# A change to a kernel

A Trainium2 kernel in Tile. Each change is traced through the code before it is run; then its result is given, and at the end why.

## The inputs

From the reference program:

~~~python
D_MODEL = 2048
BATCH = 1
SEQ = 256
DEPTH = 2
CHUNK = 64
Q_BLOCK = 128
N_MIXERS = 2
CONV_WIDTH = 31
N_HEADS = 16
QK_NOPE_DIM = 128
QK_ROPE_DIM = 64
V_HEAD_DIM = 128
Q_LORA_RANK = 512
KV_LORA_RANK = 512
D_FF = 4 * D_MODEL
ROPE_THETA = 10000.0
NORM_EPS = 1e-6
LN_EPS = 1e-5
N_CONV_LAYERS = (DEPTH + 1) // 2
N_MLA_LAYERS = DEPTH // 2
kernel_name = "hybrid_conformer_conv_mla_sqrelu_trunk"
_drawn_inputs = setup_inputs
def setup_inputs(seed: int = 0) -> dict:
    key = jax.random.key(seed)
    ks = iter(jax.random.split(key, 32))
    f32 = jnp.float32
    def dense(shape, fan_in):
        return jax.random.normal(next(ks), shape, f32) * (fan_in ** -0.5)
    def gain(shape):
        return 1.0 + 0.02 * jax.random.normal(next(ks), shape, f32)
    def bias(shape):
        return 0.02 * jax.random.normal(next(ks), shape, f32)
    Nc, Nm, D = N_CONV_LAYERS, N_MLA_LAYERS, D_MODEL
    x = jax.random.normal(next(ks), (BATCH, SEQ, D), f32)
    positions = jnp.broadcast_to(jnp.arange(SEQ, dtype=jnp.int32)[None, :], (BATCH, SEQ))
    return {
        "x": x,
        "positions": positions,
        "norm_mixer_g": gain((DEPTH, D)),
        "norm_mlp_g": gain((DEPTH, D)),
        "conv_w_pw1": dense((Nc, D, 2 * D), D),
        "conv_b_pw1": bias((Nc, 2 * D)),
        "conv_w_dw": dense((Nc, CONV_WIDTH, D), CONV_WIDTH),
        "conv_b_dw": bias((Nc, D)),
        "conv_ln_g": gain((Nc, D)),
        "conv_ln_b": bias((Nc, D)),
        "conv_w_pw2": dense((Nc, D, D), D),
        "conv_b_pw2": bias((Nc, D)),
        "mla_w_in": dense((Nm, D, Q_LORA_RANK + KV_LORA_RANK + QK_ROPE_DIM), D),
        "mla_q_norm_g": gain((Nm, Q_LORA_RANK)),
        "mla_kv_norm_g": gain((Nm, KV_LORA_RANK)),
        "mla_w_q_up": dense((Nm, Q_LORA_RANK, N_HEADS * (QK_NOPE_DIM + QK_ROPE_DIM)), Q_LORA_RANK),
        "mla_w_kv_up": dense((Nm, KV_LORA_RANK, N_HEADS * (QK_NOPE_DIM + V_HEAD_DIM)), KV_LORA_RANK),
        "mla_w_o": dense((Nm, N_HEADS * V_HEAD_DIM, D), N_HEADS * V_HEAD_DIM),
        "mlp_w1": dense((DEPTH, D, D_FF), D),
        "mlp_w2": dense((DEPTH, D_FF, D), D_FF),
        "final_norm_g": gain((D,)),
    }
def setup_inputs(seed=0):
    import zlib
    import numpy as np
    out = dict(_drawn_inputs(seed))
    spreads = {}
    factors = {'norm_mixer_g': 4.019,
     'conv_b_pw1': 4.105,
     'conv_ln_g': 3.94,
     'conv_ln_b': 4.626,
     'conv_b_pw2': 2.671,
     'mla_q_norm_g': 8.0,
     'mla_kv_norm_g': 8.0,
     'final_norm_g': 2.905}
    for name, (base, spread) in spreads.items():
        noise = np.random.default_rng([zlib.crc32(name.encode()), seed]).standard_normal(out[name].shape)
        drawn = base * np.exp(spread * noise) if base else spread * noise
        out[name] = __import__('jax').numpy.asarray(drawn.astype(out[name].dtype))
    for name, factor in factors.items():
        out[name] = (out[name] * factor).astype(out[name].dtype)
    return out
~~~

## The kernel

This version passes the check below. Parts that the changes do not touch are left out, as marked.

~~~python
import math
from contextlib import ExitStack
from fractions import Fraction
import concourse.bass as bass
import concourse.tile as tile
from concourse import mybir
from concourse._compat import with_exitstack
from concourse.masks import make_identity
F32 = mybir.dt.float32
F32R = mybir.dt.float32r
BF16 = mybir.dt.bfloat16
I32 = mybir.dt.int32
AF = mybir.ActivationFunctionType
ALU = mybir.AluOpType
AX = mybir.AxisListType
P = 128
D = 2048
KC = D // P
T = 2
S = T * P
FF = 4 * D
NB = 512
NNB = D // NB
W = 31
PAD = W - 1
H = 16
DN = 128
DR = 64
DV = 128
QR = 512
KR = 512
CHUNK = 64
PARTS = 4
PAD_CONST = 24
PAD_VECS = 16
PAD_SMALL = 8
PAD_RIGHT = 40
PAD_XT = 16
PAD_ASIDE = 16
PAD_KV = 48
PAD_STATS = 48
# ... lines 42 to 55 stand in the diff
LAST_ORDER = ((range(8), range(8)),) * 2
N_S, N_U, N_T = 9, 3, 3
REST_TURN = 3
N_WARM = 14
N_WARM_LN = (4, 20, 6)
TOKENS_AT = 3
EPS = 1e-6
LN_EPS = 1e-5
SCALE = (DN + DR) ** -0.5
NEG = -1.0e30
TWO_PI = 2.0 * math.pi
def two_pi_parts(n, bits=6):
    rest = Fraction("6.283185307179586476925286766559005768394338798750")
    parts, lsb = [], Fraction(1, 8)
    for _ in range(n):
        q = (rest // lsb) * lsb
        parts.append(float(q))
        rest -= q
        lsb /= 1 << bits
    return parts
PI_PARTS = two_pi_parts(9)
@with_exitstack
def trunk_kernel(
    ctx: ExitStack,
    tc: tile.TileContext,
    x: bass.AP,
    positions: bass.AP,
    norm_mixer_g: bass.AP,
    norm_mlp_g: bass.AP,
    conv_w_pw1: bass.AP,
    conv_b_pw1: bass.AP,
    conv_w_dw: bass.AP,
    conv_b_dw: bass.AP,
    conv_ln_g: bass.AP,
    conv_ln_b: bass.AP,
    conv_w_pw2: bass.AP,
    conv_b_pw2: bass.AP,
    mla_w_in: bass.AP,
    mla_q_norm_g: bass.AP,
    mla_kv_norm_g: bass.AP,
    mla_w_q_up: bass.AP,
    mla_w_kv_up: bass.AP,
    mla_w_o: bass.AP,
    mlp_w1: bass.AP,
    mlp_w2: bass.AP,
    final_norm_g: bass.AP,
    inv_freq: bass.AP,
    out: bass.AP,
):
    nc = tc.nc
    PSUM = bass.MemoryType.PSUM
    const = ctx.enter_context(tc.tile_pool(name="const", bufs=1))
    main = ctx.enter_context(tc.tile_pool(name="main", bufs=1))
    wpool = ctx.enter_context(tc.tile_pool(name="wpool", bufs=2))
    small = ctx.enter_context(tc.tile_pool(name="small", bufs=1))
    psum, psum_cx = {}, [ExitStack()]
    def repool(name, **banks):
        psum_cx[0].close()
        psum_cx[0] = ExitStack()
        psum.clear()
        for kind, n in banks.items():
            psum[kind] = psum_cx[0].enter_context(tc.tile_pool(name=kind + name, bufs=n, space=PSUM, reuse_waits="tile"))
    ctx.callback(lambda: psum_cx[0].close())
    const.tile([P, PAD_CONST], F32, name="pad_const")
    small.tile([P, PAD_SMALL], F32, tag="pad_small", name="pad_small", bufs=1)
    edge = ctx.enter_context(tc.tile_pool(name="edge", bufs=1, side="right"))
    pad_right = edge.tile([P, PAD_RIGHT], F32, name="pad_right")
    nc.gpsimd.memset(pad_right, 0.0)
    uid = [0]
    def nm(s):
        uid[0] += 1
        return f"{s}_{uid[0]}"
    def acc_tile():
        return psum["acc"].tile([P, NB], F32, tag="acc", name=nm("acc"))
    def tr_tile():
        return psum["tr"].tile([P, NB], F32, tag="tr", name=nm("tr")) if "tr" in psum else acc_tile()
    def load(srcs, nj, pool=None):
        shape = [P, nj, sum(src.shape[-1] for src in srcs)]
        if pool is None:
            raw = wpool.tile(shape, F32, tag="raw", name=nm("raw"), bufs=3)
# ... lines 136 to 142 left out
    def split_half(raw, h, eng):
        _, nj, cols = raw.shape
        js = slice(h * nj // 2, (h + 1) * nj // 2)
        hi = wpool.tile([P, nj // 2, cols], F32R, tag="hi", name=nm("hi"), bufs=WB)
        lo = wpool.tile([P, nj // 2, cols], F32R, tag="lo", name=nm("lo"), bufs=WB)
        nc.scalar.activation(hi, raw[:, js, :], AF.Copy)
# ... lines 149 to 167 left out
    def hi_part(ps, hi, scale=1.0):
        nc.scalar.activation(hi, ps, AF.Copy, scale=scale)
    def lo_part(ps, hi, lo, scale=None):
        if scale is None:
            nc.vector.tensor_tensor(lo, ps, hi.bitcast(F32), op=ALU.subtract)
        else:
            nc.vector.scalar_tensor_tensor(
                out=lo, in0=ps, scalar=scale, in1=hi.bitcast(F32), op0=ALU.mult, op1=ALU.subtract
# ... lines 176 to 255 left out
    def open_xt(name, pad=0):
        pool = right_pool(name, 1)
        xt[:] = [
            pool.tile([P, KC // NNB, 2 * S], F32R, name=nm("xt")) for _ in range(NNB)
# ... lines 260 to 268 left out
    def residual_stage(last, gain, r_scale=None):
        ssq = small.tile([P, T, NNB], F32, tag="ssq", name=nm("ssq"), bufs=2) if last else None
        def add(n, ps, t):
            sl = slice(n * NB, (n + 1) * NB)
# ... lines 273 to 279 left out
        def prepare(n, only=None):
            sl = slice(n * NB, (n + 1) * NB)
            if last:
# ... lines 283 to 285 left out
                for t in range(T) if only is None else [only]:
                    nc.scalar.activation(spare[-1](), xs[:, t, sl], AF.Square, accum_out=ssq[:, t, n : n + 1])
        return ssq, add, prepare
    def product_A(w, k_lo, nk, hi, lo, add, prepare, blocks=range(NNB), due=(), finish=None, before=None):
        due = list(due)
        for n in blocks:
# ... lines 292 to 298 left out
            for u in range(nk // 4):
                wjs.append(load_split([rows(w, k_lo + 4 * u, 4, n * NB, NB)], 4))
# ... lines 301 to 316 left out
            else:
                for t in range(T):
                    add(n, ps, t)
                due.append(n)
# ... lines 321 to 328 left out
        def __init__(self, prep, run, after=(), now=None):
# ... lines 330 to 334 left out
    def split_into(parts, src):
        nc.scalar.activation(parts[0], src, AF.Copy)
# ... lines 337 to 376 left out
    def mlp(layer, ssq, next_gain, finish=None, before=None, last_w1=None):
# ... lines 378 to 386 left out
        def up_units(hs, q, p, extra):
            held = {}
            def up_unit(b):
# ... lines 390 to 392 left out
                def chunk(h):
# ... lines 394 to 396 left out
                    def run(parts):
                        if not ps:
                            ps.append(acc_tile()[:, :S])
# ... lines 400 to 410 left out
                    def out():
# ... lines 412 to 414 left out
                        if n == 0:
                            nc.scalar.activation(aside, xh(0).bitcast(F32), AF.Copy)
# ... lines 417 to 424 left out
            def square():
                n_s[0] += 1
                v = held["u"]
                if early_s:
                    held["f"] = f = f_tile()
                    open_f.append(f)
                    nc.scalar.activation(f[:, 0:4, :].rearrange("p (b t) n -> p b (t n)", b=2), v, AF.Square)
                    held["src"], shape = f[:, 1:8, :], [P, 7, P]
                else:
                    nc.scalar.activation(v, v, AF.Square)
                    held["src"], shape = v, [P, 2, S]
                held["hl"] = [mp.tile(shape, F32R, tag="s" + c, name=nm("s" + c), bufs=N_S) for c in "hl"]
            def forms():
                if early_s:
                    f = held["f"]
                    nc.vector.tensor_tensor(
                        f[:, 4:6, :], f[:, 0:1, :].broadcast_to([P, 2, P]), f[:, 1:3, :], op=ALU.subtract
# ... lines 442 to 453 left out
        def down_units(hs, q, n2, held, final):
# ... lines 455 to 460 left out
            if last and not made_stage:
                made_stage.append(residual_stage(True, next_gain, r2))
# ... lines 463 to 467 left out
            tail = last and n2 == NNB // 2 - 1 and finish is not None
            kept, kept_uv = [], []
            def xs_add(n, src, t):
                sl = slice(n * NB, (n + 1) * NB)
# ... lines 472 to 525 left out
            def plain_unit(p):
                def chunk(k):
# ... lines 528 to 530 left out
                    def run(parts):
                        if tail and p >= NPAIR - 3:
                            if k == 0:
                                kept.append((p, parts))
# ... lines 535 to 540 left out
                    if p == NPAIR - 2 and last and n2 == NNB // 2 - 1:
# ... lines 542 to 546 left out
            def seven_unit(p, src):
# ... lines 548 to 557 left out
                def close_one():
                    while open_f:
                        todo.pop(0)()
                    kept_uv.append(mp.tile([P, 2, NB], F32, tag="W", name=nm("W"), bufs=1))
                    nc.scalar.activation(kept_uv[0][:, 0, :], banks["P1"], AF.Copy)
# ... lines 563 to 574 left out
                def place():
                    tt.append(mp.tile([P, 2, NB], F32, tag="T", name=nm("T"), bufs=N_T))
                    nc.gpsimd.dma_start(tt[0], src[:, 0:1, :].broadcast_to([P, 2, NB]))
                def join():
                    nc.gpsimd.dma_start(tt[0], src[:, 1:3, :], accum_op=ALU.add)
                places.append(place)
                joins.append(join)
                def one(raw, parts):
                    if closing:
                        sums_left.append(n2)
                    parts["one"] = hi_lo(1)
                    tt.append(mp.tile([P, 2, NB], F32, tag="V", name=nm("V"), bufs=1))
# ... lines 587 to 614 left out
            for p in order:
# ... lines 616 to 623 left out
                made.append(unit)
            return made
        with ExitStack() as cx:
            mp = cx.enter_context(tc.tile_pool(name=f"mp{layer}", bufs=1, reuse_waits="tile"))
# ... lines 628 to 631 left out
            spare.append(lambda: mp.tile([P, 2, NB], F32, tag="W", name=nm("W"), bufs=1)[:, 0, :])
            def norm():
                r = rms_rstd(ssq, NNB, D, "n")
# ... lines 635 to 665 left out
    with ExitStack() as cx:
        cv = cx.enter_context(tc.tile_pool(name="cv", bufs=1, reuse_waits="tile"))
        cv2 = cx.enter_context(tc.tile_pool(name="cv2", bufs=2, reuse_waits="tile"))
        squares_to = cv.tile([P, NB], F32, name="squares_to")
        spare.append(lambda: squares_to)
# ... lines 671 to 683 left out
        cn = cv.tile([P, T, D], F32, tag="tok", name="cn")
# ... lines 685 to 687 left out
        stats = cv.tile([P, T, KC // 2, 6], F32, name="stats")
# ... lines 689 to 697 left out
            elif n < NU + KC // 2:
                raws[n] = load([rows(conv_w_pw2[0], 2 * (n - NU), 2, 0, 2 * NB)], 2)
        def conv_half(n, h):
            if n < NU + KC // 2:
                wjs[n, h] = split_half(raws[n], h, nc.gpsimd if 0 < n + h and (n, h) < (NU + 1, 1) else nc.vector)
        def conv_split(n):
            conv_half(n, 0)
            conv_half(n, 1)
        def conv_w(n, j):
            half = raws[n].shape[1] // 2
            hi, lo = wjs[n, j // half]
            return hi[:, j % half, :], lo[:, j % half, :]
        def conv_mm(c, k0, nk=4):
            for k in range(k0, k0 + nk):
                wh, wl = conv_w(UC * c + k // 8, k % 8)
                for b in range(2):
                    bs = slice(b * P, (b + 1) * P)
                    o = pss[c][b][:, :S]
                    nc.tensor.matmul(o, wh[:, bs], xh(k), start=k == 0, stop=False)
                    nc.tensor.matmul(o, wh[:, bs], xl(k), start=False, stop=False)
                    nc.tensor.matmul(o, wl[:, bs], xh(k), start=False, stop=k == KC - 1)
        pss, ubs, pcs, cas, cts, sides, left = {}, {}, {}, {}, {}, {}, {}
        rest = lambda c: LAST_REST[c - KC + 3] if c > KC - 4 else REST[min(c, 2)]
        n_side = lambda c: LAST_SIDE[c - KC + 3] if c > KC - 4 else SIDE
        tap = lambda c, w: w_dw[:, w * KC + c : w * KC + c + 1]
        def sum_tile():
            return psum["sum"].tile([P, NB], F32, tag="sum", name=nm("sum"))
        def ca_part(c):
            if c // 2 not in cas:
                cas[c // 2] = cv2.tile([P, 2 * S], F32, tag="ca", name=nm("ca"))
            return cas[c // 2][:, c % 2 * S : (c % 2 + 1) * S]
        def glu(c):
            ub = ubs[c] = cv2.tile([P, PAD + S], F32, tag="ub", name=nm("ub"), bufs=3)
            (nc.vector if c == KC - 1 else nc.gpsimd).memset(ub[:, 0:PAD], 0.0)
            sg = cv2.tile([P, S], F32, tag="sg", name=nm("sg"), bufs=1)
            va, ga = pss.pop(c)
            nc.scalar.activation(sg, ga[:, :S], AF.Sigmoid, bias=b_pw1[:, KC + c : KC + c + 1])
            if c == KC - 1:
                nc.vector.scalar_tensor_tensor(
                    out=ub[:, PAD:], in0=va[:, :S], scalar=b_pw1[:, c : c + 1], in1=sg, op0=ALU.add, op1=ALU.mult
                )
            else:
                vb = cv2.tile([P, S], F32, tag="vb", name=nm("vb"), bufs=1)
                nc.scalar.activation(vb, va[:, :S], AF.Identity, bias=b_pw1[:, c : c + 1])
                nc.gpsimd.tensor_tensor(ub[:, PAD:], vb, sg, op=ALU.mult)
        def product(c, w):
            pr = cv2.tile([P, S], F32, tag="tp", name=nm("tp"), bufs=sum(LAST_SIDE))
            nc.scalar.activation(pr, ubs[c][:, w : w + S], AF.Copy, scale=tap(c, w))
            return pr
        def diag(c, w):
            if c == KC - 2:
                t, j = divmod(w - W + BUT_ONE_PE, 4)
                dg = cn[:, t, (KC - 4 + j) * P : (KC - 3 + j) * P]
            else:
                dg = cv2.tile([P, P], F32, tag="dg", name=nm("dg"), bufs=LAST_PE)
            nc.scalar.activation(dg, ident, AF.Copy, scale=tap(c, w))
            return dg
        dgs, last_sum, turns = [], [], {}
        but_one, but_one_sum = [], []
        def last_products(w0, w1):
            for w in range(w0, w1):
                nc.tensor.matmul(
                    last_sum[0], dgs[w], ubs[KC - 1][:, w : w + S], start=w == 0, stop=w == LAST_PE - 1
                )
        def but_one_products():
            but_one_sum.append(acc_tile()[:, :S])
            for i, dg in enumerate(but_one):
                w = W - BUT_ONE_PE + i
                nc.tensor.matmul(
                    but_one_sum[0], dg, ubs[KC - 2][:, w : w + S], start=i == 0, stop=i == BUT_ONE_PE - 1
                )
        def start_sum(c):
            w = 0
            if c < KC - 1:
                pcs[c] = sum_tile()[:, :S]
                nc.scalar.activation(
                    pcs[c], ubs[c][:, 0:S], AF.Identity, bias=b_dw[:, c : c + 1], scale=tap(c, 0)
                )
                w = 1
            else:
# ... lines 778 to 784 stand in the diff
            left[c] = list(range(w + n, W - BUT_ONE_PE if c == KC - 2 else W))
            left[c].insert(min(JOIN, len(left[c]) - 1), None)
        def side_sum(c):
            ps = sides[c]
            step = 1
            while step < len(ps):
                for i in range(0, len(ps) - step, 2 * step):
                    nc.gpsimd.tensor_tensor(ps[i], ps[i], ps[i + step], op=ALU.add)
                step *= 2
        def dve_tap(c):
            w = left[c].pop(0)
            out = pcs[c]
            if w is None:
                nc.vector.tensor_tensor(out, out, sides[c][0], op=ALU.add)
                return
            if c == KC - 1 and w == LAST_PE + n_side(c):
                nc.vector.tensor_scalar(
                    out, ubs[c][:, w : w + S], scalar1=tap(c, w), scalar2=b_dw[:, c : c + 1],
                    op0=ALU.mult, op1=ALU.add,
                )
                return
            if not left[c]:
                if c >= KC - 2:
                    half = cv2.tile([P, S], F32, tag="half", name=nm("half"), bufs=1)
                    nc.vector.scalar_tensor_tensor(
                        out=half, in0=ubs[c][:, w : w + S], scalar=tap(c, w), in1=out, op0=ALU.mult, op1=ALU.add
                    )
                    nc.vector.tensor_tensor(ca_part(c), (last_sum if c == KC - 1 else but_one_sum)[0], half, op=ALU.add)
                    return
                out = ca_part(c)
            nc.vector.scalar_tensor_tensor(
                out=out, in0=ubs[c][:, w : w + S], scalar=tap(c, w), in1=pcs[c], op0=ALU.mult, op1=ALU.add
            )
        def dve_taps(c, fill):
            n, last = 0, turns.get("last")
            lead = 0 if c in (0, KC - 1) else LEAD
            while sum(len(v) for v in left.values()) > rest(c):
                ready = [k for k in sorted(left) if left[k] and (k < c or n >= lead)]
                if not ready:
                    break
                if ready[-1] == KC - 1 and len(left[KC - 1]) == 1 and len(ready) > 1:
                    ready.pop()
                k = next((k for k in ready[:2] if k != last), None)
                if fill and (k is None or n >= FILL_AT[c == KC - 1]):
                    fill.pop(0)()
                if k is None:
                    k = ready[0]
                if c == KC - 1 and k == c and len(left[c]) == 1:
# ... lines 833 to 841 stand in the diff
                last = turns["last"] = k
                n += 1
            while fill:
                fill.pop(0)()
        def to_tokens(c):
            if c % 2 == 0:
                cts[c // 2] = acc_tile() if c == KC - 2 else tr_tile()
            ct = cts[c // 2]
            for t in range(T):
                q = 2 * t + c % 2
                nc.tensor.transpose(
# ... lines 853 to 869 stand in the diff
        for i in range(4):
            w_rows.append(cv.tile([P, P], F32, tag="stage", name=nm("stage"), bufs=6))
            taps = conv_w_dw[0].rearrange("w (c p) -> (w c) p", p=P)[i * NW : (i + 1) * NW, :]
            nc.sync.dma_start(w_rows[i][:NW, :], taps)
        conv_load(2)
        vecs2_rows = stage_rows(cv, vec_rows2, nc.sync)
# ... lines 876 to 881 stand in the diff
            ms0 = cv.tile([P, T], F32, name="ms0")
            for h in range(2):
                hs = slice(h * D // 2, (h + 1) * D // 2)
                nc.scalar.activation(xn[:, 1, hs], xs[:, 1, hs], AF.Square, accum_out=xsq[:, h : h + 1])
            for n in range(NNB):
                nc.vector.bn_stats(xst[:, n, :], xs[:, 0, n * NB : (n + 1) * NB])
            turn((vecs, vecs_cv), vecs_rows)
            keep_warm(xs[:, 1, D - P :], N_WARM)
            nc.vector.bn_aggr(xmv, xst.rearrange("p a b -> p (a b)"))
            nc.vector.tensor_tensor(ms0[:, 0:1], xmv[:, 0:1], xmv[:, 0:1], op=ALU.mult)
            nc.vector.tensor_tensor(ms0[:, 0:1], ms0[:, 0:1], xmv[:, 1:2], op=ALU.add)
            nc.vector.tensor_scalar(
                ms0[:, 1:2], xsq[:, 0:1], scalar1=xsq[:, 1:2], scalar2=1.0 / D, op0=ALU.add, op1=ALU.mult
            )
            r0 = rsqrt(ms0, T, EPS, "n")
            def norm0(n):
                for t in range(T):
                    nc.vector.tensor_scalar(
                        xn[:, t, n * NB : (n + 1) * NB], xs[:, t, n * NB : (n + 1) * NB],
                        scalar1=r0[:, t : t + 1], scalar2=None, op0=ALU.mult,
                    )
            def turn0(n):
                for j in range(2):
                    pt = acc_tile() if n == 2 else sum_tile() if n == 1 or j == 1 else None
                    to_T(xn, 4 * n + 2 * j, xh, xl, g_mix[0], pt)
            for n in range(NNB):
                norm0(n)
            conv_half(0, 0)
            turn0(0)
            conv_half(0, 1)
            conv_load(3)
            turn0(1)
            pss[0] = [acc_tile() for _ in range(2)]
            conv_half(1, 0)
            turn0(2)
            conv_half(1, 1)
            conv_mm(0, 0)
            turn0(3)
            conv_mm(0, 4)
            conv_load(4)
            turn((vecs2_cv, vecs2), vecs2_rows)
            conv_mm(0, 8)
            pt = tr_tile()
            for i in range(4):
                nc.tensor.transpose(pt[:, i * NW : (i + 1) * NW], w_rows[i][:NW, :], ident[:NW, :NW])
            nc.vector.tensor_copy(w_dw, pt[:, : 4 * NW])
            conv_split(2)
            conv_mm(0, 12)
            for c in range(1, KC + 1):
                n = UC * c
# ... lines 932 to 940 stand in the diff
                    conv_half(n + 1, 0)
                start_sum(c - 1)
                if c < KC:
                    conv_half(n + 1, 1)
                    dve_taps(c - 1, fill)
                    conv_load(n + 4)
                    side_sum(c - 1)
                    conv_mm(c, 0, 8)
                    if c < KC - 1:
                        conv_half(n + 2, 0)
                        conv_half(n + 2, 1)
                else:
                    side_sum(c - 1)
                    conv_half(n, 0)
                    conv_half(n, 1)
                    conv_half(n + 1, 0)
                    warm(AF.Sqrt)
                    dve_taps(c - 1, fill)
                    conv_load(n + 4)
                for f in copies:
                    f()
                if c < KC:
                    conv_mm(c, 8)
                    if c > KC - 4:
                        dgs.extend(diag(KC - 1, w) for w in range(len(dgs), min(len(dgs) + 8, LAST_PE)))
                    if c == KC - 1:
                        but_one.extend(diag(KC - 2, w) for w in range(W - BUT_ONE_PE, W))
                    if c > 2:
                        to_tokens(c - 3)
# ... lines 970 to 977 stand in the diff
                nc.vector.bn_aggr(mv[:, t, :], stats[:, t, :, :].rearrange("p a b -> p (a b)"))
            rl = rsqrt(mv[:, :, 1], T, LN_EPS, "n")
            warm(AF.Silu)
            repool("m", acc=8)
            ps2 = [[acc_tile() for _ in range(T)] for _ in range(2)]
            def ln_norm(jj):
                ks = slice(2 * jj * P, (2 * jj + 2) * P)
                for t in range(T):
                    nc.vector.tensor_scalar(
                        cn[:, t, ks], cn[:, t, ks], scalar1=mv[:, t, 0:1], scalar2=rl[:, t : t + 1],
                        op0=ALU.subtract, op1=ALU.mult,
                    )
            def ln_swish(jj):
                pt = tr_tile()
                for j in range(2):
                    k = 2 * jj + j
                    for t in range(T):
                        nc.tensor.transpose(
                            pt[:, j * S + t * P : j * S + (t + 1) * P], cn[:, t, k * P : (k + 1) * P], ident
                        )
                sp = pt.rearrange("p (j n) -> p j n", j=2)
                for ks in ((0, 1), (1, 2)) if jj == 0 else ((0, 2),):
                    for j in range(*ks):
                        k = 2 * jj + j
                        nc.scalar.activation(
                            sp[:, j, :], sp[:, j, :], AF.Silu, bias=ln_b[:, k : k + 1], scale=ln_g[:, k : k + 1]
                        )
                    js, ks = slice(*ks), slice(2 * jj + ks[0], 2 * jj + ks[1])
                    nc.scalar.activation(sh[:, ks, :], sp[:, js, :], AF.Copy)
                    nc.vector.tensor_tensor(sl_[:, ks, :], sp[:, js, :], sh[:, ks, :].bitcast(F32), op=ALU.subtract)
            sh_kt = lambda k, t: sh[:, k, t * P : (t + 1) * P]
            sl_kt = lambda k, t: sl_[:, k, t * P : (t + 1) * P]
            NP = KC // 2
            for jj in range(3):
                ln_norm(jj)
            for jj in range(2):
                ln_swish(jj)
            keep_warm(ident, N_WARM_LN[2])
            for m in range(NP):
                if m + 3 < NP:
                    ln_norm(m + 3)
                if 0 < m < NP - 2:
                    ln_swish(m + 2)
                for j in range(2):
                    if m == 0 and j == 1:
                        ln_swish(2)
                    k = 2 * m + j
                    wh, wl = conv_w(NU + m, j)
                    for b in range(2):
                        bs = slice(b * NB, (b + 1) * NB)
                        for t in range(T):
                            mm3(ps2[b][t], sh_kt(k, t), sl_kt(k, t), wh[:, bs], wl[:, bs], k == 0, k == KC - 1)
                    if m == 0 and j == 0:
                        conv_half(NU + 1, 1)
                conv_split(NU + m + 2)
                conv_load(NU + m + 5)
                t, i = divmod(m, NNB)
                sl = slice(i * NB, (i + 1) * NB)
                nc.vector.tensor_tensor(xs[:, t, sl], xs[:, t, sl], b2[:, sl], op=ALU.add)
        open_xt("xt0", PAD_XT)
        ssq, add, prepare = residual_stage(True, g_mlp[0])
        for b in range(2):
            for t in range(T):
                add(b, ps2[b], t)
        product_A(conv_w_pw2[0], 0, KC, sh_kt, sl_kt, add, prepare, range(2, NNB), range(2))
    HR = DR // 2
    with tc.tile_pool(name="rt", bufs=1, reuse_waits="tile") as rt:
        pos_i = rt.tile([P, T], I32, name="pos_i")
        nc.scalar.dma_start(pos_i, positions[0].rearrange("(t p) -> p t", p=P))
        pos = rt.tile([P, T], F32, name="pos")
        nc.vector.tensor_copy(pos, pos_i)
        fr = rt.tile([P, HR], F32, name="fr")
        nc.scalar.dma_start(fr, inv_freq[0:1, :].partition_broadcast(P))
        an = rt.tile([P, T, HR], F32, name="an")
        for t in range(T):
            nc.vector.tensor_scalar(an[:, t, :], fr, scalar1=pos[:, t : t + 1], scalar2=None, op0=ALU.mult)
        MAGIC = 1.5 * 2.0**23
        BIG = 2048.0
        k1 = rt.tile([P, T, HR], F32, name="k1")
        k2 = rt.tile([P, T, HR], F32, name="k2")
# ... lines 1058 to 1094 left out
    with ExitStack() as cx:
# ... lines 1096 to 1098 left out
        spare.append(lambda: scratch)
        def rope(dst, src, t, nh, eng):
            a, b = src[:, :, 0:HR], src[:, :, HR:DR]
            cb = cos[:, t : t + 1, :].broadcast_to([P, nh, HR])
            sb = sin[:, t : t + 1, :].broadcast_to([P, nh, HR])
# ... lines 1104 to 1117 left out
        def unit(key, srcs, shape):
            pieces[key] = len(units)
            units.append((srcs, shape))
# ... lines 1121 to 1127 left out
        def q_units(g):
            hs = slice(g * HG, (g + 1) * HG)
# ... lines 1130 to 1162 left out
        def start_unit(key, h):
            n = pieces[key]
            pending.append((n + LOOK, h))
# ... lines 1166 to 1184 left out
        for t in range(T):
            row = slice(DR + t * (P - DR) // 2, DR + t * (P - DR) // 2 + 1)
            nc.vector.memset(mk[row, (t + 1) * P - CHUNK : (t + 1) * P], NEG)
            nc.vector.memset(mq[row, t * P : t * P + CHUNK], 1.0)
        nc.scalar.activation(kpB[DR:, :], mk[DR:, :], AF.Copy)
        for i in range(2):
            for j in range(HG):
                nc.scalar.activation(qpB[i][DR:, j, :], mq[DR:, :], AF.Copy)
# ... lines 1193 to 1197 left out
        def squares(src, dim):
            sq = small.tile([P, T, 1], F32, tag="sq", name=nm("sq"))
            for t in range(T):
                nc.scalar.activation(scratch, src[:, t, :dim], AF.Square, accum_out=sq[:, t, :])
# ... lines 1202 to 1215 left out
        def kv_piece(g, i, c):
# ... lines 1217 to 1223 left out
            if c < 2:
                o = po[:, :S]
                ns = slice(c * (DN + DV), c * (DN + DV) + DN)
# ... lines 1227 to 1232 left out
            else:
                t = c - 2
                ts = slice(t * P, (t + 1) * P)
# ... lines 1236 to 1240 left out
        def qn_piece(g, i):
# ... lines 1242 to 1247 left out
            ns = slice(i * DN, (i + 1) * DN)
# ... lines 1249 to 1254 left out
        def qp_piece(g, t):
# ... lines 1256 to 1258 left out
            ts = slice(t * P, (t + 1) * P)
# ... lines 1260 to 1263 left out
            nc.scalar.activation(qr, o.rearrange("p (h n) -> p h n", h=HG), AF.Copy)
# ... lines 1265 to 1267 left out
            later.append([4 if g == 0 else 3, lambda: qp_parts(qp, hl)])
# ... lines 1269 to 1280 left out
        def qp_turn(g, m):
# ... lines 1282 to 1291 left out
            hs = slice(2 * m, 2 * m + 2)
            o = pt.rearrange("p (i n) -> p i n", i=2)
            nc.scalar.activation(qpAs[g][:, hs, :], o, AF.Copy)
            nc.scalar.activation(qpB[g % 2][:DR, hs, :], o[:DR], AF.Copy)
# ... lines 1296 to 1306 left out
        def scores(h):
# ... lines 1308 to 1312 left out
            for t, at_, n in sides:
                o = ss[:, at_ : at_ + n]
                ts = slice(t * P, (t + 1) * P)
# ... lines 1316 to 1322 left out
            for t, at_, n in sides:
                nc.scalar.activation(
                    pr[:, at_ : at_ + n], ss[:, at_ : at_ + n], AF.Exp, bias=mx[:, t : t + 1], scale=SCALE,
                    accum_out=zs[:, t : t + 1],
# ... lines 1327 to 1333 left out
        def weights_turn(h):
# ... lines 1335 to 1339 left out
            nc.scalar.activation(pT, pt[:, : 3 * P], AF.Copy)
        def values(h):
            g, i = divmod(h, HG)
            pT = pTs.pop(h)
            vs = slice(i * DV, (i + 1) * DV)
# ... lines 1345 to 1352 left out
        def o_piece(k):
# ... lines 1354 to 1358 left out
            for b in range(2):
                bs = slice(b * NB, (b + 1) * NB)
                for t in range(T):
                    mm3(ps_o[b][t], oh_kt(k, t), ol_kt(k, t), wh[:, bs], wl[:, bs], k == 0, k == H - 1)
        with tc.manual_schedule():
# ... lines 1364 to 1371 left out
            for k in range(KC):
# ... lines 1373 to 1377 left out
                if k == KC - 4:
                    r = rms_rstd(ssq, NNB, D, "n")
                wh, wl = w_at(("kv", u), j)
                for t in range(T):
                    for i in range(2):
                        ns = slice(i * NKV, (i + 1) * NKV)
                        mm3(ps[t][i][:, :NKV], xh_kt(k, t), xl_kt(k, t), wh[:, ns], wl[:, ns], k == 0, k == KC - 1)
            for t in range(T):
                for i in range(2):
                    nc.scalar.activation(
                        ckv[:, t, i * NKV : (i + 1) * NKV], ps[t][i][:, :NKV], AF.Copy, scale=r[:, t : t + 1]
                    )
            ps = [acc_tile() for _ in range(T)]
            for k in range(KC):
# ... lines 1392 to 1400 left out
                if k == 3:
                    normed(ckv, KR, sq)
                    kps = []
                    for t in range(T):
# ... lines 1405 to 1410 left out
                        kps.append(hhl.rearrange("p a b -> p (a b)").bitcast(F32))
# ... lines 1412 to 1415 left out
                if k == 13:
# ... lines 1417 to 1420 left out
                    nc.scalar.activation(kpA, pt[:, :S], AF.Copy)
                    nc.scalar.activation(kpB[:DR, :], pt[:DR, S:], AF.Copy)
            cq = at.tile([P, T, QR], F32, tag="cx", name="cq")
            for t in range(T):
                nc.scalar.activation(cq[:, t, :], ps[t], AF.Copy, scale=r[:, t : t + 1])
            sq = squares(cq, QR)
            gp.append(right_pool("gp", 2))
# ... lines 1428 to 1488 left out
        product_A(mla_w_o[0], 0, H, oh_kt, ol_kt, add, prepare, range(2, NNB), range(2))
# ... lines 1490 to 1494 left out
    def gained(t, n):
        sl = slice(n * NB, (n + 1) * NB)
        nc.vector.tensor_tensor(xs[:, t, sl], xs[:, t, sl], fin["g"][:, sl], op=ALU.mult)
    def finish(ssq, t):
# ... lines 1499 to 1502 left out
        n = NNB - 1
# ... lines 1504 to 1506 left out
        n = NNB - 2
# ... lines 1508 to 1513 left out
        for n in range(NNB):
            ob = xs[:, t, n * NB : (n + 1) * NB]
            if n >= NNB // 2:
# ... lines 1517 to 1519 left out
            else:
                nc.scalar.activation(ob, ob, AF.Copy, scale=y)
            nc.sync.dma_start(out[0, t * P : (t + 1) * P, n * NB : (n + 1) * NB], ob)
    part = []
    def before(ssq):
        for t in range(T):
            m = small.tile([P, 1], F32, tag="msp", name=nm("msp"), bufs=2)
            nc.vector.tensor_reduce(m, ssq[:, t, : NNB // 2], axis=AX.X, op=ALU.add)
            nc.vector.tensor_scalar(m, m, scalar1=1.0 / D, scalar2=EPS, op0=ALU.mult, op1=ALU.add)
            part.append(m)
            for n in range(NNB // 2):
# ... lines 1531 to 1537 left out
def kernel(**inputs):
# ... lines 1539 to 1546 left out
    w2 = w2.reshape(2, FF // P // 2, 2, P, NNB // 2, 2, NB).transpose(0, 1, 4, 3, 2, 5, 6)
    given["mlp_w1"] = np.ascontiguousarray(w1).reshape(2, FF // P, P, D)
    given["mlp_w2"] = np.ascontiguousarray(w2).reshape(2, FF // P // 2, NNB // 2, P, 4 * NB)
    given["inv_freq"] = (10000.0 ** (-np.arange(0, DR, 2, dtype=np.float64) / DR)).astype(np.float32)[None, :]
    for name, a in given.items():
        arrays[f"in_{name}"] = a
        args.append(nc.dram_tensor(f"in_{name}", a.shape, mybir.dt.from_np(a.dtype), kind="ExternalInput").ap())
    args.append(nc.dram_tensor("out_0", (1, S, D), F32, kind="ExternalOutput").ap())
# ... lines 1555 to 1558 left out
~~~

## The check

Each version is built for the chip and then run in the instruction-level simulator with its race detector on. The run must end, and the outputs must be finite and agree with the reference within bounds. A version can fail by a data race, a semaphore race, a deadlock, NaN or inf, wrong values, a read of memory that it has not written, or a refusal by the build. The simulator fills memory that was never written with NaN and refuses most reads of bytes that still belong to an earlier tile. Tile gives a tile its slot at its first write; tiles of one tag take their slots in the order in which the code first writes them, while other ready work may be reordered; a deadlock over slots is found when the kernel is built.

## Change 1, to the kernel above

~~~diff
--- before.py
+++ after.py
@@ -42,14 +42,14 @@
 PAD_O = 16
 WB = 6
 LOOK = WB // 2 - 1
-LAST_PE = 18
-BUT_ONE_PE = 8
+LAST_PE = 16
+BUT_ONE_PE = 4
 SIDE = 2
 LAST_SIDE = (3, 6, 6)
 JOIN = 14
 LEAD = 7
 REST = (16, 18, 22)
-LAST_REST = (20, 16, 0)
+LAST_REST = (16, 8, 0)
 FILL_AT = (5, 15)
 AHEAD = 10
 LAST_SEVENS = ((range(4), range(4)), (range(3), range(3)))
@@ -778,7 +778,7 @@
                 pcs[c] = acc_tile()[:, :S]
                 o = sum_tile()[:, :S]
                 last_sum.append(o)
-                last_products(0, LAST_PE // 2)
+                last_products(0, LAST_PE - TOKENS_AT)
                 w = LAST_PE
             n = n_side(c)
             sides[c] = [product(c, w + i) for i in range(n)]
@@ -833,9 +833,6 @@
                     while fill:
                         fill.pop(0)()
                 dve_tap(k)
-                if c == KC - 1 and k == KC - 3 and not left[k]:
-                    to_tokens(k)
-                    last_products(LAST_PE // 2, LAST_PE - TOKENS_AT)
                 if c == KC - 1 and k == KC - 2 and not left[k]:
                     to_tokens(k)
                     last_products(LAST_PE - TOKENS_AT, LAST_PE)
@@ -853,17 +850,31 @@
                     ct[:, q * P : (q + 1) * P], ca_part(c)[:, t * P : (t + 1) * P], ident
                 )
         def ln_stats(c):
-            fill = []
-            if c % 2 == 1:
-                ct = cts[c // 2]
+            if c % 2 == 0:
+                return [], []
+            m, ct = c // 2, cts[c // 2]
+            ks = slice((c - 1) * P, (c + 1) * P)
+            def copy():
+                nc.scalar.activation(cn[:, :, ks], ct.rearrange("p (t n) -> p t n", t=T), AF.Copy)
+            def sums():
+                s = xst[:, m % NNB, :T]
                 for t in range(T):
-                    fill.append(
-                        lambda t=t: nc.vector.bn_stats(stats[:, t, c // 2, :], ct[:, t * S : (t + 1) * S])
+                    nc.scalar.activation(
+                        cn[:, t, ks], ct[:, t * S : (t + 1) * S], AF.Copy, accum_out=s[:, t : t + 1]
                     )
-                fill.append(lambda: nc.scalar.activation(
-                    cn[:, :, (c - 1) * P : (c + 1) * P], ct.rearrange("p (t n) -> p t n", t=T), AF.Copy
-                ))
-            return fill
+                nc.scalar.activation(
+                    stats[:, :, m, 1:5:3], s.unsqueeze(2).broadcast_to([P, T, 2]), AF.Copy, scale=1.0 / S
+                )
+                for t in range(T):
+                    nc.scalar.activation(
+                        squares_to[:, t * S : (t + 1) * S], cn[:, t, ks], AF.Square, bias=stats[:, t, m, 1:2],
+                        scale=-1.0, accum_out=stats[:, t, m, 2:3],
+                    )
+            if c < KC - 1:
+                return [], [sums]
+            return [
+                lambda t=t: nc.vector.bn_stats(stats[:, t, m, :], ct[:, t * S : (t + 1) * S]) for t in range(T)
+            ], [copy]
         conv_load(0)
         conv_load(1)
         w_rows = []
@@ -876,6 +887,8 @@
         nc.sync.dma_start(b2, conv_b_pw2[0:1, :].partition_broadcast(P))
         with tc.manual_schedule():
             warm(AF.Sqrt)
+            nc.gpsimd.memset(stats[:, :, : KC // 2 - 1, 0:4:3], S / 2.0)
+            nc.gpsimd.memset(stats[:, :, : KC // 2 - 1, 5:6], 0.0)
             xst = cv.tile([P, NNB, 6], F32, name="xst")
             xsq = cv.tile([P, 2], F32, name="xsq")
             xmv = cv.tile([P, 2], F32, name="xmv")
@@ -932,9 +945,9 @@
                 conv_load(n + 3)
                 if c == KC:
                     but_one_products()
+                    to_tokens(KC - 3)
                 glu(c - 1)
-                fill = ln_stats(c - 4 if c < KC else KC - 3) if c > 3 else []
-                fill, copies = fill[:T], fill[T:]
+                fill, copies = ln_stats(c - 4 if c < KC else KC - 3) if c > 3 else ([], [])
                 if c < KC:
                     pss[c] = [acc_tile() for _ in range(2)]
                 if c < KC:
@@ -970,8 +983,9 @@
                     conv_mm(c, 12)
             keep_warm(ident, N_WARM_LN[0])
             to_tokens(KC - 1)
-            for f in ln_stats(KC - 1):
-                f()
+            for fs in ln_stats(KC - 1):
+                for f in fs:
+                    f()
             keep_warm(ident, N_WARM_LN[1])
             mv = small.tile([P, T, 2], F32, tag="mv", name=nm("mv"))
             for t in range(T):
~~~

### Trace

1. The diff, in order.
   - Constants: `LAST_PE` 18→16, `BUT_ONE_PE` 8→4, `LAST_REST` (20,16,0)→(16,8,0). They reach the `dg` tag, the diagonals in `cn` and the `left` lists.
   - `start_sum(15)`: first group is `last_products(0, 13)`, not 0..8.
   - `dve_taps`: the branch on k == 13 goes, with its `to_tokens(13)` and middle products.
   - `ln_stats`: returns a pair. For c < 15, ACT computes sums and squares into `xst`, `stats`, `cn` and `squares_to`. Channel pair 7 keeps `bn_stats`.
   - Two GpSimd memsets of `stats`.
   - `to_tokens(13)` moves to the start of trip c = 16.
   - The callers unpack the pair.

2. Diagonals. `dgs.extend(... range(len(dgs), min(len(dgs) + 8, LAST_PE)))` runs for c > 12: c=13 gives 0..7, c=14 gives 8..15, c=15 nothing. There are 16 tiles in `bufs=LAST_PE` = 16 slots, so none recycles while held. `last_products(0, 13)` needs 0..12, and the later call needs 13..15. `start=w == 0` and `stop=w == LAST_PE - 1` each occur once, and as the two ranges adjoin, removing the middle call leaves no tap out.

3. Tap coverage. For c=14, taps are 0 (start), 1..6 (sides), `range(7, 27)` on DVE, and 27..30 on PE. That is 31. For c=15, 0..15 are on PE, 16..21 sides, 22..30 DVE, again 31. The initializing write tests `w == LAST_PE + n_side(c)` = 22, the first list entry, so `pcs[15]` is written before it is read. `JOIN` enters at min(14, 8) = 8, ahead of tap 30. Coverage closes.

4. The moved `to_tokens(13)` reads `ca_part(13)`. Is channel 13 finished after `dve_taps(14)`? Lengths are 29 up to c=12, 28 for c=13, 21 for c=14, 10 for c=15. First trip: `dve_taps(0)` takes 29 to 16. Trip 1: 45 to 18 in 27 steps; seven go to channel 0, leaving 9, which alternation finishes. Trip 2: {2, 20}. Trip 3 onward ends near {4, 18}, or {3, 19} by parity, total 22.

5. `dve_taps(13)` starts from {11:4, 12:18, 13:28}, total 50, with rest 16, so 34 steps. Channel 11 ends, and 12 and 13 alternate to {12:1, 13:15}; from {3, 19} it is {2, 14}. `dve_taps(14)` starts at 37 with rest 8: 29 steps. The first seven finish 12 and leave 13 at 9 on either parity. The next 22 alternate 14, 13, ...: after 18 steps 13 is empty, and four more go to 14, which has used 13 and holds 8. The total is exactly 8 with `left[13]` empty. So `ca_part(13)` is written before the transposes, and `to_tokens(12)` in trip 15 has its data too.

6. Might more steps reach `None` before `side_sum`, which follows `dve_taps` for c < 16? Channel 13 uses at most 14 entries (indices 0..13), channel 14 uses 13, and `None` sits at index 14 in both. The join stays after the sum. In trip 16 `side_sum(15)` precedes `dve_taps(15)`.

7. `dve_taps(15)` starts {14:8, 15:10}. They alternate for about 16 steps; channel 14 empties, triggering `to_tokens(14)` and `last_products(13, 16)`. Channel 15 then still holds `None` and tap 30, and the final add reads `last_sum` after the stop matmul.

8. PSUM slots. The PE queue of trip 16 now begins with `but_one_products`, transposes of 13, products 0..12. `cts[6]` was allocated by `to_tokens(12)` in trip 15, so the move takes no new tile. `cts[5]` is read by the `copies` of trip 15 ahead of that allocation. `pcs[13]` is finished earlier than before, so `last_sum` needs no more `sum` banks. The `acc` tiles keep their order: `but_one_sum`, `pcs[15]`, `cts[7]`. The bank counts are in lines left out, but demand at each point does not rise. `ub` has 3 slots, and channel 12 ended in trip 15 before channel 15's memset takes its slot. No wait cycle is seen.

9. `cn` as scratch. `divmod(w - 27, 4)` gives t=0, j=0..3: columns 12P..16P of row 0, no index outside. `but_one_products` reads them at the top of trip 16. `sums` for m=6 overwrites 12P..14P and is traced after `dve_taps(15)`; m=7's copy comes after the loop. Tile orders write after read on the tile.

10. The statistics layout. `ct` holds q = 2t + c%2, so `ct[:, t*S:(t+1)*S]` is the 256 channels of pair m. The slices give: `0:4:3` → entries 0, 3 = 128.0; `1:5:3` → 1, 4 = sum/256; entry 2 = sum of (mean − x)²; entry 5 = 0. If the six entries are count, mean and summed squared deviation for even and odd halves, aggregation gives count 256, the right mean and the right variance. The Trainium skill does not state that layout; the passing code only shows that two triples make six. The pattern fits it throughout, but this remains the numeric dependency.

11. Who writes each entry? The memsets cover `: KC // 2 - 1`, m=0..6; m=7 is filled by `bn_stats`. `sums` runs for odd c: c = 1..11 through trips 5..15 and 13 in trip 16, hence m=0..6. Each of the 96 columns per partition has a writer before `bn_aggr`.

12. Operand order in `sums`. Accumulators fill `s`, a scaled Copy reads `s`, then Square takes `bias=stats[:, t, m, 1:2]`. The Trainium skill warns that a ScalarE accumulator used by the next operation goes stale without a semaphore; these are tile accesses, so Tile places those waits. `xst` is assigned before `sums` is called; its early use ends in `bn_aggr(xmv, ...)`, and the reuse has an ordered write. Rows m % 4 recycle after their read.

13. Legality. ACT reads PSUM and writes SBUF fp32. The memsets are SBUF only, as GpSimd requires. `squares_to` is 512 columns and the use spans 2×256. Patterns have at most three free dimensions. `unsqueeze` and stepped slices rest on the builder's API; no printed rule refuses them. No tile is added, and two `dg` slots go, so space does not grow.

14. Weighing: no certain fault appears. The riskiest access is `to_tokens(KC - 3)` reading `ca_part(13)`; it is closed by `while sum(len(v) for v in left.values()) > rest(c)` with rest 8 and the alternation of step 5. The residual doubt is the `stats` entry layout. The forecast is a pass.

Verdict before the run: it passes the check (chance of passing: 85 in 100).

### Result

The version passed the check. It also gave the right result on a Trainium2 chip.

## Why change 1 passed

A near version read memory that it had not written, or went out of bounds:

~~~text
RuntimeError: Attempt to read data for psum tensor tr_347_2926 (id: 66) accessed memory that's potentially conflicting with
  - tr_300_2560 (line 131, id: 59)
~~~

From that version to this one:

~~~diff
--- before.py
+++ after.py
@@ -779,5 +779,5 @@
                 o = sum_tile()[:, :S]
                 last_sum.append(o)
-                last_products(0, LAST_PE // 2)
+                last_products(0, LAST_PE - TOKENS_AT)
                 w = LAST_PE
             n = n_side(c)
@@ -834,7 +834,4 @@
                         fill.pop(0)()
                 dve_tap(k)
-                if c == KC - 1 and k == KC - 3 and not left[k]:
-                    to_tokens(k)
-                    last_products(LAST_PE // 2, LAST_PE - TOKENS_AT)
                 if c == KC - 1 and k == KC - 2 and not left[k]:
                     to_tokens(k)
@@ -949,4 +946,5 @@
                 if c == KC:
                     but_one_products()
+                    to_tokens(KC - 3)
                 glu(c - 1)
                 fill, copies = ln_stats(c - 4 if c < KC else KC - 3) if c > 3 else ([], [])
~~~

The easiest place to break is the moved `to_tokens(KC - 3)`. The removed branch needed `dve_taps(15)` to pop channel 13's last tap. With `LAST_REST = (16, 8, 0)` that never happens: the lists enter `dve_taps(13)` at {11:3, 12:19, 13:28}, leave at {12:2, 13:14}, and `dve_taps(14)` spends 29 steps down to {14:8}. Channel 13 is empty one call too early, so `k == KC - 3` is never met. The rule is in the code: a trigger on a list's last pop fires only in the call that makes that pop.

The near version kept that branch. `cts[6]`, a `tr` tile, got only channel 12's transposes, the column blocks q = 0 and 2. `sums` then read `ct[:, t * S : (t + 1) * S]`, which takes in q = 1 and 3. The message fits: a read of `tr_347_2926` meets bytes of `tr_300_2560`, and the printed code reads `cts[6]` only in `sums`. `last_products(LAST_PE // 2, LAST_PE - TOKENS_AT)`, products 8 to 12, was skipped too; the run stopped with the read error, so the effect of that wrong sum on the outputs was never compared.

Here `to_tokens(KC - 3)` is unconditional at trip 16, after `ca_part(13)` is complete, and `last_products(0, LAST_PE - TOKENS_AT)` issues 0 to 12 directly.

The trace in hindsight. The forecast was right. Step 5 decided it: the recount gives 34 steps in `dve_taps(13)` and 29 in `dve_taps(14)`, with channel 13 empty and 8 entries left on channel 14. The parity left open in step 4 resolves to {3, 19} after `dve_taps(12)`, so {2, 14} is the case that occurs. Step 2 covers the removed products.



Step 8 rested on bank counts in left-out lines, step 10 on a guessed layout of the six statistics, and step 13 on unprinted builder rules. The passing run, with the right result on a chip, settles the layout and the operands for this kernel, and shows that the banks suffice. The trace did not say that the old trigger would have become dead under the new rests.

To carry over. When a change alters how many taps each call leaves over, rerun the counts and check that every action tied to a list's last pop still fires in the call its condition names. If it does not, list which transposes and products it carried and find who issues them now.
